# A change to a kernel

A Trainium2 kernel in raw Bass. Each change is traced through the code before it is run; then its result is given, and at the end why.

## The inputs

From the reference program:

~~~python
D_MODEL = 1024
BATCH = 1
SEQ = 256
DEPTH = 2
DEC_BATCH = 8
DEC_SEQ = 8
PAST_LEN = 2048
PAGE_SIZE = 128
GLA_HEADS = 4
GLA_DK = 64
GLA_DV = 128
GLA_RANK = 16
GLA_TAU = 16.0
GLA_CHUNK = 64
SB_HEADS = 4
SB_DIM = 64
SB_BLOCK = 128
SB_BIAS_INIT = -8.0
CONV_CH = 256
CONV_WIDTH = 31
D_FF = 2816
EPS = 1e-6
GLA_QK = GLA_HEADS * GLA_DK
GLA_V = GLA_HEADS * GLA_DV
SB_W = SB_HEADS * SB_DIM
MIX_WIDTH = GLA_V + SB_W + CONV_CH
IN_SIZES = (GLA_QK, GLA_QK, GLA_V, GLA_V, GLA_RANK, SB_W, SB_W, SB_W, 2 * CONV_CH)
IN_COLS = sum(IN_SIZES)
kernel_name = "hymba_gla_stickbreak_conformer_macaron_step"
_drawn_inputs = setup_inputs
def setup_inputs(seed: int = 0) -> dict:
    key = jax.random.key(seed)
    keys = jax.random.split(key, 32)
    f32 = jnp.float32
    nrm = lambda i, shape, scale: jax.random.normal(keys[i], shape, f32) * scale
    gain = lambda i, shape: 1.0 + 0.02 * jax.random.normal(keys[i], shape, f32)
    n_pages = PAST_LEN // PAGE_SIZE
    n_used = DEC_BATCH * n_pages
    n_pool = n_used + (n_used + 3) // 4
    page_table = jax.random.permutation(keys[4], n_pool)[:n_used].reshape(DEC_BATCH, n_pages).astype(jnp.int32)
    L, D, F = DEPTH, D_MODEL, D_FF
    return {
        'x_prompt': nrm(0, (BATCH, SEQ, D), 1.0),
        'x_sample': nrm(1, (DEC_BATCH, DEC_SEQ, D), 1.0),
        'cache_sb_k': nrm(2, (L, n_pool, PAGE_SIZE, SB_HEADS, SB_DIM), 1.0),
        'cache_sb_v': nrm(3, (L, n_pool, PAGE_SIZE, SB_HEADS, SB_DIM), 1.0),
        'page_table': page_table,
        'state_gla': nrm(5, (L, DEC_BATCH, GLA_HEADS, GLA_DK, GLA_DV), 1.0),
        'state_conv': nrm(6, (L, DEC_BATCH, CONV_WIDTH - 1, CONV_CH), 0.5),
        'ffn1_norm_pre': gain(7, (L, D)),
        'ffn1_norm_post': gain(8, (L, D)),
        'ffn1_w_gate': nrm(9, (L, D, F), D ** -0.5),
        'ffn1_w_up': nrm(10, (L, D, F), D ** -0.5),
        'ffn1_w_down': nrm(11, (L, F, D), F ** -0.5),
        'mix_norm_pre': gain(12, (L, D)),
        'mix_norm_post': gain(13, (L, D)),
        'w_in': nrm(14, (L, D, IN_COLS), D ** -0.5),
        'gla_w_a2': nrm(15, (L, GLA_RANK, GLA_QK), GLA_RANK ** -0.5),
        'gla_b_a': nrm(16, (L, GLA_QK), 0.1),
        'gla_norm': gain(17, (L, GLA_V)),
        'sb_bias': SB_BIAS_INIT + nrm(28, (L, SB_HEADS), 0.1),
        'conv_w': nrm(18, (L, CONV_WIDTH, CONV_CH), CONV_WIDTH ** -0.5),
        'conv_b': nrm(19, (L, CONV_CH), 0.02),
        'conv_norm_g': gain(20, (L, CONV_CH)),
        'conv_norm_b': nrm(21, (L, CONV_CH), 0.02),
        'w_out': nrm(22, (L, MIX_WIDTH, D), MIX_WIDTH ** -0.5),
        'ffn2_norm_pre': gain(23, (L, D)),
        'ffn2_norm_post': gain(24, (L, D)),
        'ffn2_w_gate': nrm(25, (L, D, F), D ** -0.5),
        'ffn2_w_up': nrm(26, (L, D, F), D ** -0.5),
        'ffn2_w_down': nrm(27, (L, F, D), F ** -0.5),
    }
def setup_inputs(seed=0):
    import zlib
    import numpy as np
    out = dict(_drawn_inputs(seed))
    spreads = {}
    factors = {'ffn1_norm_post': 2.881,
     'gla_norm': 14.361,
     'sb_bias': 8.0,
     'conv_norm_g': 16.857,
     'conv_norm_b': 16.859,
     'ffn2_norm_pre': 3.912,
     'ffn2_norm_post': 16.243,
     'mix_norm_post': 3.111}
    for name, (base, spread) in spreads.items():
        noise = np.random.default_rng([zlib.crc32(name.encode()), seed]).standard_normal(out[name].shape)
        drawn = base * np.exp(spread * noise) if base else spread * noise
        out[name] = __import__('jax').numpy.asarray(drawn.astype(out[name].dtype))
    for name, factor in factors.items():
        out[name] = (out[name] * factor).astype(out[name].dtype)
    return out
~~~

## The kernel

This version passes the check below. Parts that the changes do not touch are left out, as marked.

~~~python
from contextlib import ExitStack
import numpy as np
import concourse.bass as bass
from concourse import mybir
ALU = mybir.AluOpType
ACT = mybir.ActivationFunctionType
F32 = mybir.dt.float32
F32R = mybir.dt.float32r
U8 = mybir.dt.uint8
I32 = mybir.dt.int32
P = 128
D = 1024
# ... lines 13 to 65 left out
        n += a.shape[1]
        parts.append(full)
    put("ident", np.eye(P))
    put("mean_d", np.full((P, P), 1.0 / D))
    put("mean_dv", np.full((P, P), 1.0 / DV))
    put("mean_ch", np.full((P, P), 1.0 / 256))
    put("ones", np.ones((P, P)))
    put("from_here", (i[:, None] >= i[None, :]).astype(np.float32))
    seg = np.ones(T)
    seg[[0, P]] = 0
    seg[TP::DT] = 0
    put("gla_keep", np.tile(seg, (P, 1)))
    put("causal", np.where(i[:, None] < i[None, :], 0, NEG))
    b, t = i[:TS] // DT, i[:TS] % DT
    qbatch, qhead, qt_ = i // 32, i // DT % H, i % DT
    mask = [np.where((b[None, :] == G * g + qbatch[:, None]) & (t[None, :] < qt_[:, None]), 0, NEG) for g in range(DB // G)]
    put("new_mask", np.concatenate(mask, 1))
    put("head_of", (qhead[:, None] == np.arange(H)[None, :]).astype(np.float32))
    put("batch_of", (b[:, None] == np.arange(DB)[None, :]).astype(np.float32))
    put("eps", np.full((P, 1), EPS))
    level = np.zeros((P, 8, P), np.uint8)
    level[:, 0] = np.eye(P)
    for n_, w in enumerate(LEVELS):
        s, q = i[:, None], i[None, :]
        level[:, n_ + 1] = (s // (2 * w) == q // (2 * w)) & (s % (2 * w) < w) & (q % (2 * w) >= w)
    return np.concatenate(parts, 1), at, level.reshape(P, 8 * P)
CONST, AT, LEVEL = constants()
SEMAPHORES = """
wa2_cleared const_loaded x_loaded0 x_loaded1 x_stored x_turned x_placed pre_loaded pre_turned pre_placed par_loaded row_loaded state_loaded state_out st_out conv_out
w_loaded0 w_loaded1 w_loaded2 w_loaded3 w_loaded4 w_loaded5 w_loaded6 w_loaded7 w_hi w_lo w_used act_step dve_step par_turned par_placed
par_ready sq_ready sx_done x_mean f7_ready gate_r gt_ready r_ready h_hi h_lo v_turned v_placed x_ready gate_act gate_up gu_hi gu_lo f_ready
fsq_ready ss_done post_mean zin_act zin_dve glu_ready cleared cst_turned cst_placed rs_placed sk_turned sk_placed
cso_turned cso_placed loga_pre loga_x loga_neg loga_l b_ready qk_d qk_e qk_ready qk_used att_done rect_done gates_ready khat_d khat_e khat_ready
knat_turned knat_ready knm_ready s1_prod st_prod s1_ready s2_ready st_done o_prod o_sq o_mean o_r o_read o_done
conv_packed conv_y conv_mean conv_d conv_v conv_var conv_r conv_n conv_done
bq_ready qb_ready pz_prod pz_neg pz_l pz_sp pz_cum pz_lw pz_w po_done
zn_prod zn_neg zn_l zn_lw wn_ready wn_turned wn_placed
kn_loaded0 kn_loaded1 kx_turned kx_stored0 kx_stored1 kz_loaded ks_loaded0 ks_loaded1 kp_loaded0 kp_loaded1 vs_loaded0 vs_loaded1 vp_loaded0 vp_loaded1 kt_turned kt_copied kt_used
z_placed z_l lw_ready w_ready wt_turned wt_placed v_used po_prod oq_placed oq_turned so_done mix_hi mix_lo yf_turned yf_placed y7_placed yx_turned y_mean y_r y_placed
"""
def keys_loaded(l, it, parity):
    return 64 * (max(TURNED[l] - 1, 0) + sum(TURNED[l] <= i <= it and i % 2 == parity for i in range(ITS)))
def scored(l, it):
    return 2 * min(it + 1, TURNED[l]) + max(it + 1 - TURNED[l], 0)
def unit_of(l, it, b):
    return sum(ITS - n for n in TURNED[:l]) * G + (it - TURNED[l]) * G + b
def per_layer(l):
    n = dict(state_loaded=64, state_out=80, st_out=32, conv_out=48, cst_turned=1, cst_placed=4, rs_placed=2, cleared=9, zin_act=6,
             zin_dve=NIN - 6, glu_ready=2, loga_pre=1, loga_x=2, loga_neg=1, loga_l=1, b_ready=2, qk_d=7, qk_e=7, qk_ready=7, qk_used=12,
             att_done=20, rect_done=6, gates_ready=1, khat_d=2, khat_e=4, khat_ready=2, knat_turned=1, knat_ready=2, knm_ready=1,
             s1_prod=1, s1_ready=1, s2_ready=2, st_prod=4, st_done=16, o_prod=4, o_sq=4, o_mean=4, o_r=4, o_read=4, o_done=4, conv_packed=2,
             conv_y=1, conv_mean=1, conv_d=2, conv_v=2, conv_var=1, conv_r=1, conv_n=2, conv_done=2, bq_ready=1, qb_ready=4, pz_prod=1,
             pz_neg=3, pz_l=3, pz_sp=3, pz_cum=1, pz_lw=3, pz_w=3, po_prod=1, po_done=1, zn_prod=1, zn_neg=1, zn_l=1, zn_lw=1,
             wn_ready=1, wn_turned=1, wn_placed=1, sk_turned=1, sk_placed=2, cso_turned=1, cso_placed=2, v_turned=6, v_placed=18,
             kz_loaded=256 if TURNED[l] else 0, kp_loaded0=256 + 64 * max(TURNED[l] - 1, 0), kp_loaded1=256 + 64 * max(TURNED[l] - 1, 0),
             ks_loaded0=256 + keys_loaded(l, ITS, 0), ks_loaded1=256 + keys_loaded(l, ITS, 1),
             vs_loaded0=256, vs_loaded1=256, vp_loaded0=256, vp_loaded1=256,
             kt_turned=8 * TURNED[l], kt_copied=8 * TURNED[l], kt_used=scored(l, ITS - 1), z_placed=ITS, z_l=ITS, lw_ready=ITS, w_ready=ITS, wt_turned=ITS,
             wt_placed=ITS, v_used=2 * ITS, oq_placed=2, oq_turned=2, so_done=8, mix_hi=8, mix_lo=8)
    return n
def level_parts(n_):
    return n_ + 1 + min(n_ + 1, 4)
def level_copies(n_):
    return 2 * (min(n_ + 1, 6) + min(n_ + 1, 4))
def zin_done(at, m):
    if m < 13:
        return at("zin_dve", m + 1)
    return at("zin_act", m - 12) if m < 19 else at("zin_dve", m - 5)
def slots():
    slot = []
    for l in range(L):
        other = 4 * (l % 2)
        attn = 4 - other
        slot += [(u + other) % SLOTS for u in range(U_FFN)]
        slot += [attn + m if m < 4 else other + (m - 4) % 4 for m in range(NIN)]
        slot += [other + (n + 3) % 4 if n < 4 else attn + n - 4 for n in range(KD)]
        slot += [(u + other) % SLOTS for u in range(U_FFN)]
    return slot
SLOT = slots()
TURN = [SLOT[:u].count(SLOT[u]) for u in range(len(SLOT))]
# ... lines 146 to 156 stand in the diff
SCORE_BANK = (4, 2)
MEAN_BANK = (3, 5, 0, 1)
class Steps:
    def __init__(self, eng, own):
        self.eng, self.own, self.count, self.last = eng, own, {}, None
    def __call__(self, ins, sem=None):
        sem = self.own if sem is None else sem
        ins.then_inc(sem, 1)
        self.count[sem.name] = self.count.get(sem.name, 0) + 1
        self.last = (sem, self.count[sem.name])
        return ins
    def settle(self):
        self.eng.wait_ge(*self.last)
def splits(u):
    return u + 1 - sum(u >= l * U_END + U_IN + M_LR for l in range(L))
def tiles_of(u):
    v = u % U_END
    v = v - U_FFN2 if v >= U_FFN2 else v
    return DOWN[(v - 2 * FT) % 3][1] if 2 * FT <= v < U_FFN else KD
def build(nc, ins, outs):
    stack = ExitStack()
    top = [nc.sbuf_base + 31 & ~31]
    def sb(name, shape, dt=F32, at=None):
        size = int(np.prod(shape[1:])) * (1 if dt == U8 else 4)
        size = size + 31 & ~31
        where = top[0] if at is None else at[0]
        if at is None:
            top[0] += size
        else:
            at[0] += size
        return nc.alloc_sbuf_tensor_at(name, shape, dt, offset=where)
    const = sb("const", [P, CONST.shape[1]])
    level = sb("level", [P, 8, P], U8)
    xT = sb("xT", [P, KD, T])
    raw_at = top[0]
    raw = sb("raw", [P, SLOTS, 8, P])
    w_l = sb("w_l", [P, SLOTS, 8, P], F32R, at=[raw_at])
    w_at = top[0]
    w_h = sb("w_h", [P, SLOTS, 8, P], F32R)
    h_at = top[0]
    hh = sb("hh", [P, KD, T], F32R)
    hl = sb("hl", [P, KD, T], F32R)
    h_end = top[0]
    fT = sb("fT", [P, KD, T])
    sq_at = top[0]
    sq = sb("sq", [P, 2, T])
    ss_at = top[0]
    ss = sb("ss", [P, T])
    sx = sb("sx", [P, T])
    rs = sb("rs", [P, T])
    rln = sb("rln", [P, T])
    rsT = sb("rsT", [P, NT])
    ht_at = top[0]
    ht = sb("ht", [P, 2, T])
    par_all = sb("par_all", [P, L, NPAR])
    sbb_all = sb("sbb_all", [P, L, H])
    wa2_all = sb("wa2_all", [P, L, 256])
    pages = sb("pages", [1, DB * PAGES], I32)
    base = top[0]
    a = [base]
    guh = sb("guh", [P, FT, T], F32R, a)
    gul_at = a[0]
    gul = sb("gul", [P, FT, T], F32R, a)
    gul_end = a[0]
    sg = sb("sg", [P, 2, T], at=a)
    gt = sb("gt", [P, 2, T], at=a)
    gr = sb("gr", [P, 2, T], at=a)
    end_ffn = a[0]
    a = [base]
    qs = sb("qs", [P, 2, T], at=a)
    ks = sb("ks", [P, 2, T], at=a)
    svn = sb("svn", [P, NT, 256], at=a)
    ext = sb("ext", [P, 2, EXT], at=a)
    qb = sb("qb", [P, 2, DB * 32], at=a)
    bq = sb("bq", [P, 1], at=a)
    cso_p = sb("cso_p", [P, 256], at=[a[0]])
    zn = sb("zn", [P, DB // G, TS], at=a)
    tn = sb("tn", [P, DB // G, TS], at=a)
    sn = sb("sn", [P, DB // G, TS], at=a)
    wTn = sb("wTn", [P, DB // G, P], at=a)
# ... lines 237 to 297 left out
    sm = {name: stack.enter_context(nc.semaphore(name)) for name in SEMAPHORES.split()}
# ... lines 299 to 308 left out
    def all_stored(eng, l):
        if TURNED[l] < ITS:
            for half in range(2):
                eng.wait_ge(sm[f"kx_stored{half}"], 64 * (unit_of(l, ITS - 1, G - 1) + 1) // 2)
    def score_bank(l, it):
        return bank[4 if it < TURNED[l] else SCORE_BANK[it % 2]]
# ... lines 315 to 321 left out
    with nc.Block() as block:
        @block.sync
        def _(sp_):
# ... lines 325 to 331 left out
            def load(u, w, l, k0, c):
                slot, n = SLOT[u], tiles_of(u)
                if BEFORE[u] is not None:
                    sp_.wait_ge(sm["w_used"], BEFORE[u] + 1)
# ... lines 336 to 348 left out
            for l in range(L):
# ... lines 350 to 353 left out
                def load_in(m):
# ... lines 355 to 358 left out
                    sp_.wait_ge(sm["w_used"], BEFORE[u] + 1)
                    sp_.dma_start(raw[:, SLOT[u], 0, :].rearrange("p (k r) -> p k r", r=16), ins["w_in"][l, :, c:c + 16].rearrange("(k p) r -> p k r", p=P)).then_inc(w_loaded[SLOT[u]], 16)
                def keys(h):
                    if h % 2 == 0:
                        page_ids(sp_, ids, h // 2, (0, 1))
                    for b in (0, 1):
                        if h < 4:
                            sp_.wait_ge(sm["w_used"], U + U_IN + 4)
# ... lines 367 to 370 left out
                def keys_staged(it):
                    if it < 2:
                        sp_.wait_ge(sm["w_used"], U + U_IN + 4)
                    elif it < TURNED[l] + 2:
                        sp_.wait_ge(*at("kt_turned" if it % 2 == 0 else "kt_used", (8 if it % 2 == 0 else 2) * TURNED[l]))
# ... lines 376 to 381 left out
                def values(it):
                    page_ids(sp_, ids, it, (0, 1))
                    for half in range(2):
                        for b in (0, 1):
                            if it < 2 and TURNED[l] < ITS:
# ... lines 387 to 398 left out
                if TURNED[l]:
# ... lines 400 to 403 left out
                    keys_staged(1)
                load_in(8)
                load_in(9)
                for m in range(7, 20):
                    load_in(m + 3)
                    for h in range(4, 2 * TURNED[l]):
                        if SLOT_OF[h - 2] == m:
                            keys(h)
                    for it in range(max(TURNED[l], 2), ITS):
                        if m == (SCORED[l][it - 2] if it - 2 >= TURNED[l] else SLOT_OF[2 * TURNED[l] - 1] + it % 2):
                            keys_staged(it)
                for it in range(ITS):
                    values(it)
                    for n in {0: (0,), 1: (1, 2), 3: (3,)}.get(it, ()):
                        load(U + U_OUT + n, ins["w_out"], l, 0, n * P)
                sp_.wait_ge(*at("v_used", 2 * ITS - 2))
                for n in range(4, KD):
                    load(U + U_OUT + n, ins["w_out"], l, 0, n * P)
                ffn(U + U_FFN2, l, ins["ffn2_w_gate"], ins["ffn2_w_up"], ins["ffn2_w_down"])
            for g in range(2):
                c = slice(g * 512, (g + 1) * 512)
                for n in range(2):
                    sp_.wait_ge(sm["y_placed"], 3 * g + n + 1)
                    sp_.dma_start(outs["y_prompt"][0, n * P:(n + 1) * P, c], yt[:, n, c]).then_inc(sm["x_stored"], 16)
                sp_.wait_ge(sm["y_placed"], 3 * g + 3)
                sp_.dma_start(outs["y_sample"].rearrange("b t d -> (b t) d")[:, c], yt[TS:P, 2, c]).then_inc(sm["x_stored"], 16)
            sp_.wait_ge(sm["x_stored"], 96)
        @block.gpsimd
        def _(pool):
            pool.memset(wa2_all[:, :, :], 0.0).then_inc(sm["wa2_cleared"], 1)
            pool.wait_ge(sm["wa2_cleared"], 1)
            for l in range(L):
                for g in range(4):
                    pool.dma_start(wa2_all[32 * g:32 * g + 16, l, :], ins["gla_w_a2"][l]).then_inc(sm["row_loaded"], 16)
                pool.dma_start(sbb_all[:, l, :], ins["sb_bias"][l:l + 1].to_broadcast([P, H])).then_inc(sm["row_loaded"], 16)
            so = sm["state_out"]
            ids = [pool.alloc_register(f"pool_page{i}") for i in range(4 * G)]
            for l in range(L):
                U = l * U_END
                def at(name, n):
                    return sm[name], (per[name] if l else 0) + n
                def keys(h):
                    if h % 2 == 0:
                        page_ids(pool, ids, h // 2, (2, 3))
                    for i, b in enumerate((2, 3)):
                        if h < 4:
                            pool.wait_ge(sm["w_used"], U + U_IN + 4)
                        else:
                            pool.wait_ge(*at("kt_turned", 4 * (h - 2) + b + 1))
                        for j in range(2):
                            pool.dma_start(heads(kpg[l][:, h % 2, b, j, :]), page(pool, ids[4 * i + 2 * (h % 2) + j], ins["cache_sb_k"], l)).then_inc(sm[f"kp_loaded{h % 2}"], 16)
                def values(it):
                    page_ids(pool, ids, it, (2, 3))
                    for half in range(2):
                        for b in (2, 3):
                            if it < 2 and TURNED[l] < ITS:
                                pool.wait_ge(*at("kt_used", scored(l, ITS - 2 + it)))
                            elif it == 0:
                                pool.wait_ge(*at("kt_turned", 57 + 2 * b + half))
                            elif it == 1:
                                pool.wait_ge(*at("kt_used", 16))
                            else:
                                pool.wait_ge(*at("v_used", 2 * it - 3 + half))
                            for n in (2 * half, 2 * half + 1):
                                pool.dma_start(heads(vpg[l][it % 2][:, b, n, :]), page(pool, ids[4 * (b - 2) + n], ins["cache_sb_v"], l)).then_inc(sm[f"{'vp' if half else 'kp'}_loaded{it % 2}"], 16)
                def load_rows(g):
                    i = g - unit_of(l, TURNED[l], 0)
                    if g >= 2:
                        pool.wait_ge(sm["kx_turned"], g - 1)
                    page_ids(pool, ids, TURNED[l] + i // G, (i % G,))
                    for n in range(4):
                        pool.dma_start(kn_[32 * n:32 * n + 32, g % 2], quarter(pool, ids[n], ins["cache_sb_k"], l)).then_inc(sm[f"kn_loaded{g % 2}"], 16)
                def store_turned(g):
                    i = g - unit_of(l, TURNED[l], 0)
                    pool.wait_ge(sm["kx_turned"], g + 1)
                    for n in range(4):
                        pool.dma_start(turned_keys[l, TURNED[l] + i // G, i % G, :, :, n, :].rearrange("(r p) a s -> p a r s", p=32),
                                       kx_[32 * n:32 * n + 32, g % 2].rearrange("p (a r) s -> p a r s", a=2)).then_inc(sm[f"kx_stored{g % 2}"], 16)
                if l:
                    pool.wait_ge(sm["v_used"], l * per["v_used"])
                    pool.wait_ge(so, 80 * l)
                    pool.wait_ge(sm["conv_out"], 48 * l)
                else:
                    pool.wait_ge(sm["w_used"], 16)
                pool.wait_ge(sm["const_loaded"], 48)
                first, stop = unit_of(l, TURNED[l], 0), unit_of(l, ITS, 0)
                for g in range(first, min(first + 2, stop)):
                    load_rows(g)
                for g in range(first, stop):
                    store_turned(g)
                    if g + 2 < stop:
                        load_rows(g + 2)
                all_stored(pool, l)
                if TURNED[l]:
                    page_ids(pool, ids, 0, range(G))
                    for h in range(2):
                        for b in range(G):
                            for j in range(2):
                                pool.dma_start(heads(kpz[:, h, b, j, :]), page(pool, ids[4 * b + 2 * h + j], ins["cache_sb_k"], l)).then_inc(sm["kz_loaded"], 16)
                pool.wait_ge(sm["w_used"], U + U_IN)
                for p_ in range(2):
                    pool.dma_start(st[:, :, p_, :], ins["state_gla"][l, :, 2 * p_:2 * p_ + 2].rearrange("b h k v -> (h k) b v")).then_inc(sm["state_loaded"], 16)
                for g in range(2):
                    pool.dma_start(cst[0:4 * HALO, g, :], ins["state_conv"][l, 4 * g:4 * g + 4].rearrange("b k c -> (b k) c")).then_inc(sm["state_loaded"], 16)
                pool.memset(ext[:, 0, 0:HALO], 0.0).then_inc(sm["cleared"], 1)
                pool.wait_ge(*at("cleared", 1))
                pool.memset(ext[:, 1, 0:HALO], 0.0).then_inc(sm["cleared"], 1)
                pool.wait_ge(*at("cleared", 2))
                pool.memset(qb[:, :, :], 0.0).then_inc(sm["cleared"], 1)
                pool.wait_ge(*at("cleared", 3))
                pool.memset(att[:, :, :, :], 0.0).then_inc(sm["cleared"], 1)
                pool.wait_ge(*at("cleared", 4))
                pool.memset(qt[:, :, :, :], 0.0).then_inc(sm["cleared"], 1)
                pool.wait_ge(*at("cleared", 5))
                pool.memset(kt[:, :, :, :], 0.0).then_inc(sm["cleared"], 1)
                pool.wait_ge(*at("cleared", 6))
                pool.memset(wTn[:, :, :], 0.0).then_inc(sm["cleared"], 1)
                pool.wait_ge(*at("cleared", 7))
                pool.memset(gv[TS:P, 2, :], 0.0).then_inc(sm["cleared"], 1)
                pool.wait_ge(*at("cleared", 8))
                pool.memset(svn[TS:P, 2, :], 0.0).then_inc(sm["cleared"], 1)
                def store_rows(name, t):
                    pool.dma_start(outs["prompt_sb_" + name][l, 0].rearrange("(n p) h d -> p n (h d)", p=P), t[:, 0:2, :]).then_inc(so, 16)
                    pool.dma_start(outs["sample_sb_" + name][l].rearrange("b t h d -> (b t) (h d)"), t[0:TS, 2, :]).then_inc(so, 16)
                for h in range(2, 2 * ITS):
                    if h < 2 * TURNED[l]:
                        keys(h)
                    if h == 8:
                        pool.wait_ge(*at("sk_placed", 2))
                        store_rows("k", skn)
                    if h == 10:
                        pool.wait_ge(*at("cso_placed", 2))
                        pool.dma_start(outs["prompt_conv_state"][l, 0], cso_p[0:HALO, :]).then_inc(sm["conv_out"], 16)
                        for g in range(2):
                            pool.dma_start(outs["sample_conv_state"][l, 4 * g:4 * g + 4].rearrange("b k c -> (b k) c"), cso[0:4 * HALO, g, :]).then_inc(sm["conv_out"], 16)
                    if h == 13:
                        pool.wait_ge(*at("v_placed", 6))
                        store_rows("v", svn)
                for it in range(ITS):
                    values(it)
                pool.wait_ge(*at("s2_ready", 2))
                pool.dma_start(outs["prompt_gla_state"][l, 0].rearrange("(p h) k v -> (h k) p v", p=2), s2[:, :, :]).then_inc(so, 16)
                pool.wait_ge(*at("st_done", 16))
                for p_ in range(2):
                    pool.dma_start(outs["sample_gla_state"][l, :, 2 * p_:2 * p_ + 2].rearrange("b h k v -> (h k) b v"), st[:, :, p_, :]).then_inc(sm["st_out"], 16)
            pool.wait_ge(sm["conv_out"], 48 * L)
            pool.wait_ge(so, 80 * L)
            pool.wait_ge(sm["st_out"], 32 * L)
        @block.tensor
        def _(pe):
            for j in range(KD):
                if j % 4 == 0:
                    pe.wait_ge(sm[f"x_loaded{j // 4}"], 48 if j == 0 else 32)
                if j >= 4:
                    pe.wait_ge(sm["x_placed"], j - 3)
                for n in range(NT):
                    rows = P if n < 2 else TS
                    ins_ = pe.transpose(bank[j % 4][:, n * P:n * P + rows], xn[0:rows, n, j * P:(j + 1) * P],
                                        cst_("ident", rows, rows))
                ins_.then_inc(sm["x_turned"], 1)
                if j == 1:
                    pe.wait_ge(sm["pre_loaded"], 16)
                    pe.transpose(bank[7][:, 256:264], parn[0:8, 0, :], cst_("ident", 8, 8)).then_inc(sm["pre_turned"], 1)
            def unit(u, out, rhs_h, rhs_l, k0=0, tiles=KD, part=None):
                slot, n = SLOT[u], tiles_of(u)
                pe.wait_ge(sm["w_lo"], u + 1)
                for k in part or range(n):
# ... lines 571 to 574 left out
                if k == n - 1:
                    last.then_inc(sm["w_used"], 1)
            def first_entry(banks):
                for q, b_ in enumerate(banks):
# ... lines 579 to 595 left out
                    last.then_inc(sm["w_used"], 1)
            def entry(u0, M, banks):
                for k in range(KD):
# ... lines 599 to 606 left out
                    for q, b_ in enumerate(banks):
                        last = pe.matmul(b_[:, 0:T], w_h[:, SLOT[u0 + q], k, :], hl[:, k, :], start=False, stop=(k == KD - 1))
                        if k == KD - 1:
                            last.then_inc(sm["w_used"], 1)
# ... lines 611 to 666 left out
            def ffn(k2, M, U0):
                g0 = FT * k2
# ... lines 669 to 672 left out
                for i in range(1, FT // 2):
                    for t in range(2):
                        if i >= 2:
                            pe.wait_ge(sm["gate_r"], g0 + 2 * (i - 2) + t + 1)
                        if k2 % 2 and i == t == 1:
                            pe.wait_ge(sm["st_done"], 16 * (k2 // 2) + 16)
                        if k2 % 2 and i == 1 and t == 0:
                            pe.wait_ge(sm["st_done"], 16 * (k2 // 2) + 8)
                        unit(U0 + 4 * i + 2 * t, ffn_bank(i, 2 * t)[:, 0:T], hh, hl)
                        if i == 1 and t == 0:
# ... lines 683 to 685 left out
                            if k2 % 2:
                                pe.wait_ge(sm["st_done"], 16 * (k2 // 2) + 12)
# ... lines 688 to 693 left out
                if k2 == 2 * L - 1:
# ... lines 695 to 729 left out
            for l in range(L):
# ... lines 731 to 826 left out
                def scores_staged(it):
# ... lines 828 to 831 left out
                    if it - 2 >= TURNED[l]:
                        pe.wait_ge(*at("z_placed", it - 1))
                    elif TURNED[l] and it % 2 == 0:
                        pe.wait_ge(*at("z_placed", it))
                    elif TURNED[l]:
                        pe.wait_ge(*at("kt_copied", 8 * TURNED[l]))
# ... lines 838 to 910 left out
                def values(it):
                    pe.wait_ge(*at("wt_placed", it + 1))
                    for j in range(4):
                        if j % 2 == 0:
                            if j == 0:
                                pe.wait_ge(*at(f"ks_loaded{it % 2}", keys_loaded(l, ITS, it % 2) + 64 * (it // 2 + 1)))
                                pe.wait_ge(*at(f"kp_loaded{it % 2}", 64 * max(TURNED[l] - 1, 0) + 64 * (it // 2 + 1)))
# ... lines 918 to 925 left out
                def gate_rows(u, out, part):
# ... lines 927 to 931 left out
                    if k == KD - 1:
                        last.then_inc(sm["w_used"], 1)
                entry(U + U_IN, M1, [in_bank(m) for m in range(4)])
                for m in range(4, NIN):
# ... lines 936 to 945 left out
                    hs = TURNS[l].get(m, (2 * ITS,))
                    h, last_h = hs[0], hs[-1]
                    if h < 2 * TURNED[l]:
                        turn_keys(h, (0, 1))
                    if m in TURNS[l] and 0 < h <= 2 * TURNED[l]:
                        scores(h - 1)
                    if m in SCORES_AT[l]:
                        scores_staged(SCORES_AT[l][m])
# ... lines 954 to 972 left out
                    if last_h < 2 * TURNED[l]:
# ... lines 974 to 1022 left out
                def out_part(first, stop, units=range(4)):
                    for i in range(first, stop):
                        k = MIX_ORDER[i]
                        pe.wait_ge(*at("mix_lo", i + 1))
                        for n in units:
# ... lines 1028 to 1033 left out
                            if i == KD - 1:
                                last.then_inc(sm["w_used"], 1)
# ... lines 1036 to 1040 left out
                if TURNED[l]:
                    pe.wait_ge(*at("kt_copied", 8 * TURNED[l]))
# ... lines 1043 to 1135 left out
        def _(act):
# ... lines 1137 to 1153 left out
            def evac_f(N, n, u, b_):
                act.wait_ge(sm["w_used"], u + 1)
# ... lines 1156 to 1207 left out
            def ffn(k2, M, U0):
                g0 = FT * k2
# ... lines 1210 to 1213 left out
                if k2 % 2:
                    act.wait_ge(sm["state_out"], (k2 + 1) // 2 * per["state_out"])
                    act.wait_ge(sm["conv_out"], (k2 + 1) // 2 * per["conv_out"])
# ... lines 1217 to 1229 left out
                for n in range(KD):
# ... lines 1231 to 1233 left out
                    evac_f(M, n, Ud + 3 * n + 2, bank[n % 4 if k2 < 2 * L - 1 else n % 2])
                if k2 < 2 * L - 1:
                    post_norm(M)
            exp_ln()
            for l in range(L):
# ... lines 1239 to 1316 left out
                for m in range(7, NIN):
                    what = UNITS_IN[m][0]
                    for h in TURNS[l].get(m, (None,)):
                        turning = h is not None and h < 2 * TURNED[l]
                        it = SCORES_AT[l].get(m) if h is None or h % 2 or h < 2 else h // 2 - 1
# ... lines 1322 to 1327 left out
                        if h is None or h == TURNS[l][m][0]:
# ... lines 1329 to 1344 left out
                    for it in WEIGHTS_AT[l].get(m, ()):
# ... lines 1346 to 1386 left out
                    if what in ("gv", "sv"):
                        act.wait_ge(sm["w_used"], U + U_IN + m + 1)
                        A(nsa(fT[:, 4 + (m + 1) % 2, :], in_bank(m)[:, 0:T], ACT.Copy), sm["zin_act"])
                act.wait_ge(*at("knat_turned", 1))
                act.wait_ge(sm["w_used"], U + U_IN + NIN)
# ... lines 1392 to 1467 left out
        def _(dve):
# ... lines 1469 to 1507 left out
                    dve.wait_ge(*done)
                    V(dve.tensor_tensor(xT[:, j, :], xT[:, j, :], ht[:, j % 2, :], ALU.add), sm["x_ready"])
                g0 = par_all[:, N // 3, 24 + 8 * (N % 3):25 + 8 * (N % 3)]
                dve.wait_ge(sm["f_ready"], 7 * N + 7)
                for half, c in enumerate((slice(0, T // 2), slice(T // 2, T))):
                    dve.wait_ge(sm["r_ready"], 3 * N + 2 + half)
                    V(dve.scalar_tensor_tensor(ht[:, 0, c], fT[:, 0, c], g0, rs[:, c], ALU.mult, ALU.mult))
                    V.settle()
                    V(dve.tensor_tensor(xT[:, 0, c], xT[:, 0, c], ht[:, 0, c], ALU.add), sm["x_ready"])
                add(1, term(1))
                for j in range(2, KD):
                    dve.wait_ge(sm["x_ready"], 9 * N + j)
                    done = term(j)
                    if more:
                        h_lo(N + 1, j - 2)
                    add(j, done)
                if more:
                    h_lo(N + 1, KD - 2)
                    h_lo(N + 1, KD - 1)
            def new_states(l, pairs):
                for pair in pairs:
                    dve.wait_ge(sm["st_prod"], l * per["st_prod"] + STATE_ORDER.index(pair) + 1)
                    for b in (2 * pair, 2 * pair + 1):
                        for p_ in range(2):
                            c0 = (b % 2) * 256 + p_ * DV
                            V(dve.scalar_tensor_tensor(st[:, b, p_, :], st[:, b, p_, :], aend[:, p_, 2 + b:3 + b], bank[S_BANK[pair]][:, c0:c0 + DV], ALU.mult, ALU.add), sm["st_done"])
            def settle_in(M, u0):
                if M % 3 == 2:
                    new_states(M // 3, (1,))
                    lo(u0 + 4)
                    new_states(M // 3, (3,))
                    lo(u0 + 5)
                    new_states(M // 3, (2,))
                    sum_squares(M)
                    lo(u0 + 6)
                    lo(u0 + 7)
                else:
                    sum_squares(M)
                    for q in range(5, 8):
                        lo(u0 + q)
                dve.wait_ge(sm["r_ready"], 3 * M + 1)
            staged = [0]
            def stage_keys(k2, units):
                stop = (unit_of(0, ITS, 0), unit_of(0, ITS, 0) + 16, unit_of(1, ITS, 0), 0)[k2]
                for _ in range(units):
                    g = staged[0]
                    if g >= stop:
                        return
                    dve.wait_ge(sm[f"kn_loaded{g % 2}"], 64 * (g // 2 + 1))
                    if g >= 2:
                        dve.wait_ge(sm[f"kx_stored{g % 2}"], 64 * (g // 2))
                    V(dve.transpose(kx_[:, g % 2].rearrange("p c (j s) -> p j c s", s=32), kn_[:, g % 2].rearrange("p j (c d) -> p j c d", d=32)), sm["kx_turned"])
                    staged[0] += 1
            def ffn(k2, M, U0):
                g0 = FT * k2
                settle_in(M, U0)
                if k2 % 2:
                    dve.wait_ge(sm["state_out"], (k2 + 1) // 2 * per["state_out"])
                    dve.wait_ge(sm["conv_out"], (k2 + 1) // 2 * per["conv_out"])
                for i in range(FT // 2):
                    for t in range(2):
                        nxt = [U0 + 4 * i + 2 * t + m + LEAD for m in range(2)]
                        dve.wait_ge(sm["w_used"], U0 + 4 * i + 2 * t + 1)
                        if i:
                            dve.wait_ge(sm["gate_act"], g0 + 2 * i + t - 1)
                        V(dve.tensor_tensor(gr[:, t, :], ffn_bank(i, 2 * t)[:, 0:T], rs[:, :], ALU.mult), sm["gate_r"])
                        if i == 0:
                            nxt = [U0 + 8, U0 + 9]
                        if i or t == 0:
                            lo(nxt[0])
                        dve.wait_ge(sm["w_used"], U0 + 4 * i + 2 * t + 2)
                        dve.wait_ge(sm["gate_act"], g0 + 2 * i + t + 1)
                        if i:
                            dve.wait_ge(sm["gu_lo"], g0 + 2 * i + t - 1)
                        V(dve.tensor_tensor(gt[:, t, :], sg[:, t, :], ffn_bank(i, 2 * t + 1)[:, 0:T], ALU.mult), sm["gate_up"])
                        V.settle()
                        V(dve.tensor_tensor(gt[:, t, :], gt[:, t, :], rs[:, :], ALU.mult), sm["gt_ready"])
                        if i or t == 0:
                            lo(nxt[1])
                        dve.wait_ge(sm["gu_hi"], g0 + 2 * i + t + 1)
                        if k2 % 2 and i == 5 and t == 0:
                            dve.wait_ge(sm["st_out"], (k2 + 1) // 2 * per["st_out"])
                        V(dve.tensor_tensor(gul[:, 2 * i + t, :], gt[:, t, :], guh[:, 2 * i + t, :].bitcast(F32), ALU.subtract), sm["gu_lo"])
                        if i and t == 0:
                            stage_keys(k2, 1)
                Ud = U0 + 2 * FT
                for n in range(KD):
                    for m in range(3):
                        if 3 * n + m + LEAD < 3 * KD + 5:
                            lo(Ud + 3 * n + m + LEAD)
                    if n < KD - 2:
                        stage_keys(k2, 1)
                    if 0 < n < KD - 1:
                        add_square(M, n)
                    if k2 == 2 * L - 1 and n in (2, 4, 6):
                        a_, b_ = (bank[4], bank[5]) if n == 4 else (bank[2], bank[3])
                        dve.wait_ge(sm["yf_turned"], n // 2)
                        V(dve.tensor_copy(yt[:, 0:2, (n - 2) * P:n * P], a_[:, :].rearrange("p (t c) -> p t c", t=2)), sm["yf_placed"])
                        V(dve.tensor_copy(yt[TS:P, 2, (n - 2) * P:n * P], b_[TS:P, 0:2 * P]), sm["yf_placed"])
                    if k2 == 2 * L - 1 and n == 7:
                        dve.wait_ge(sm["yf_turned"], 4)
                        V(dve.tensor_copy(yt[:, 0:2, 6 * P:7 * P], bank[4][:, 0:2 * P].rearrange("p (t c) -> p t c", t=2)), sm["yf_placed"])
                        V(dve.tensor_copy(yt[TS:P, 2, 6 * P:7 * P], bank[4][TS:P, 2 * P:3 * P]), sm["yf_placed"])
                if k2 < 2 * L - 1:
                    post_norm(M, bank[3])
            def place_x(j):
                dve.wait_ge(sm["x_turned"], j + 1)
                V(dve.tensor_copy(xT[:, j, :], bank[j % 4][:, 0:T]), sm["x_placed"])
            place_x(0)
            place_x(1)
            dve.wait_ge(sm["pre_turned"], 1)
            V(dve.tensor_copy(par_all[:, 0, 0:8], bank[7][:, 256:264]), sm["pre_placed"])
            dve.wait_ge(sm["pre_placed"], 1)
            place_x(2)
            place_x(3)
            h_lo(0, 0)
            place_x(4)
            h_lo(0, 1)
            lo(0)
            place_x(5)
            h_lo(0, 2)
            place_x(6)
            h_lo(0, 3)
            place_x(7)
            for j in range(4, KD):
                h_lo(0, j)
            lo(1)
            lo(2)
            dve.wait_ge(sm["par_turned"], 1)
            turned = bank[7][:, 0:L * P].rearrange("p (l c) -> p l c", l=L)
            V(dve.tensor_copy(par_all[:, 0, 8:], turned[:, 0, 8:NPAR]), sm["par_placed"])
            V(dve.tensor_copy(par_all[:, 1, :], turned[:, 1, 0:NPAR]), sm["par_placed"])
            dve.wait_ge(sm["par_placed"], 2)
            for c in (24, 40):
                V(dve.tensor_scalar(par_all[:, :, c:c + 8], par_all[:, :, c:c + 8], 0.5, None, ALU.mult), sm["par_ready"] if c == 40 else None)
            lo(3)
            lo(4)
            for l in range(L):
                U = l * U_END
                M1 = 3 * l + 1
                sbb = sbb_all[:, l, :]
                def at(name, n):
                    return sm[name], (per[name] if l else 0) + n
                def par(name, c):
                    return par_all[:, l, PAR[name] + c:PAR[name] + c + 1]
                ffn(2 * l, 3 * l, U)
                settle_in(M1, U + U_IN)
                tapped = {}
                def conv(k):
                    if k == 0:
                        V.settle()
                    for c in range(2):
                        v = ext[:, c, HALO + TP:].rearrange("p (b t) -> p b t", b=DB)[:, :, k:k + DT]
                        for n, (out, x) in enumerate(((yT[:, c, 0:TP], ext[:, c, k:k + TP]),
                                       (yT[:, c, TP:T].rearrange("p (b t) -> p b t", b=DB), v))):
                            if k == 0:
                                V(dve.tensor_scalar(out, x, par("conv_w", c), par("conv_b", c), ALU.mult, ALU.add))
                            else:
                                dve.wait_ge(*tapped[c, n])
                                V(dve.scalar_tensor_tensor(out, x, par("conv_w", 2 * k + c), out, ALU.mult, ALU.add),
                                  sm["conv_y"] if k == TAPS - 1 and c == n == 1 else None)
                            tapped[c, n] = V.last
                def blocks(t, w, half=None):
                    if w <= 4:
                        v = t.rearrange("p a (n t) -> p (a n) t", t=2 * w)
                        return v if half is None else v[:, :, half * w:half * w + w]
                    v = t[:, :, 0:TP].rearrange("p a (n t) -> p a n t", t=2 * w)
# ... lines 1675 to 1699 left out
                def scaled_in(m):
                    what, c, _ = UNITS_IN[m]
                    dve.wait_ge(sm["w_used"], U + U_IN + m + 1)
# ... lines 1703 to 1731 left out
                for m in range(7, NIN):
# ... lines 1733 to 1796 left out
                    for h in TURNS[l].get(m, ()):
                        if h >= 2 and h % 2 == 0:
                            log_weights(h // 2 - 1)
                    if m in SCORES_AT[l]:
                        log_weights(SCORES_AT[l][m])
# ... lines 1802 to 1934 left out
~~~

## The check

Each version is built for the chip and then run in the instruction-level simulator with its race detector on. The run must end, and the outputs must be finite and agree with the reference within bounds. A version can fail by a data race, a semaphore race, a deadlock, NaN or inf, wrong values, a read of memory that it has not written, or a refusal by the build. The simulator fills memory that was never written with NaN and refuses most reads of bytes that still belong to an earlier tile. The race detector takes semaphore waits and drains, with what follows from them, as order. Queue order serves between TensorE's matmuls and transposes, except in the row-tile case below; on another engine it does not order a compute instruction's write after an earlier compute instruction's read, whatever the distance. It also counts as data races, when nothing orders them, two engines on one PSUM bank and 32-partition quadrant, reads included; two matmuls from different row tiles of one tiling mode into one bank and quadrant; and two Pool instructions in which different Q7 cores both read or both write the same 16 partitions, the cores being counted from each operand's start partition. A wait on an engine's compute instruction covers its earlier compute instructions. Most reads of SBUF or PSUM bytes last written under another tensor's name are refused, padding included.

## Change 1, to the kernel above

~~~diff
--- before.py
+++ after.py
@@ -146,11 +146,10 @@
 BEFORE = [max((v for v in range(u) if SLOT[v] == SLOT[u]), default=None) for u in range(len(SLOT))]
 TAPS_EARLY = {14: 1, 15: 1, 16: 1, 17: 1, 18: 1, 19: 1}
 TAPS_LATE = {9: 2, 10: 2, 11: 2, 12: 1, 13: 1, 14: 2, 16: 2, 18: 2, 19: 1, 20: 3, 21: 2, 22: 2}
-TURNED = (8, 0)
-TURNS = ({7: (0,), 8: (1,), 9: (2,), 10: (3, 4), 11: (5,), 12: (6, 7), 13: (8,), 14: (9,), 15: (10,), 16: (11,), 17: (12,), 18: (13,),
-          19: (14,), 20: (15,), 21: (16,), 22: (17,)}, {})
-SCORES_AT = ({}, {9: 0, 10: 1, 12: 2, 13: 3, 15: 4, 17: 5, 19: 6, 21: 7})
-WEIGHTS_AT = ({14: (2, 3), 16: (1, 4), 18: (0, 5), 20: (6,)}, {14: (2, 3), 16: (1, 4), 18: (0, 5), 20: (6,)})
+TURNED = (4, 0)
+TURNS = ({7: (0,), 8: (1,), 9: (2,), 10: (3,), 11: (4,), 12: (5,), 13: (6,), 14: (7,), 15: (8,)}, {})
+SCORES_AT = ({16: 4, 18: 5, 20: 6, 21: 7}, {9: 0, 10: 1, 12: 2, 13: 3, 15: 4, 17: 5, 19: 6, 21: 7})
+WEIGHTS_AT = ({15: (0,), 16: (1, 2), 18: (3,), 19: (4,), 20: (5,)}, {14: (2, 3), 16: (1, 4), 18: (0, 5), 20: (6,)})
 KEYS_EARLY = ((0,), ())
 SLOT_OF = {h: m for m, hs in TURNS[0].items() for h in hs}
 SCORED = [{it: m for m, it in at.items()} for at in SCORES_AT]
~~~

### Trace

1. The diff, line by line.
 - `TURNED` goes (8, 0) to (4, 0). It feeds `unit_of`, `keys_loaded`, `scored`, `per_layer`, `all_stored`, the Pool loads of `kn_` and stores of `kx_`, and the DVE's `stage_keys`.
 - `TURNS[0]` ends at h = 8, at m = 15. `SCORES_AT[0]` gains its 4..7 at m = 16, 18, 20, 21. `WEIGHTS_AT[0]` is moved. Between them they feed the layer 0 loops of PE, ACT, DVE and SP.

2. Unit counts under the new `TURNED`. ITS is 8 (layer 1 schedules its 0..7) and G is 4, from `range(G)` and batches (0,1), (2,3).
 - `unit_of(0, 4, 0)` = 0, `unit_of(0, 8, 0)` = 16, and `unit_of(1, 8, 0)` = 16 + 32 = 48.
 - Layer 0 previously had no staged units; it now has g = 0..15, and layer 1 has 16..47.
 - `all_stored` for layer 0 waits for 64*16//2 = 512 per half. Eight units per half at 64 each give 512, so that count agrees.

3. Staging stops in `stage_keys`: `stop` is (16, 32, 48, 0) for k2 = 0..3, where it was (0, 16, 32, 0). Calls per ffn are i = 1..10 at t = 0, ten of them, plus n = 0..5, six more. That is 16, so the budget fits. What changes is that k2 = 0 now stages; formerly `if g >= stop: return` left at once.

4. SP schedule for layer 0.
 - `SLOT_OF[7]` = 14, so `keys_staged(4)` falls at m = 14 and `keys_staged(5)` at 15. `SCORED[0][4]` = 16 and `SCORED[0][5]` = 18 place its 6 and 7.
 - `keys(4..7)` go to m = 9..12. Every lookup exists.
 - h = 8 gives `scores(7)` on PE and `log_weights(3)` on DVE; its 4..7 follow from `SCORES_AT`. The ACT handling of weights is left out.

5. Question: can the first staged unit get its rows in the first ffn? DVE, k2 = 0, U0 = 0, i = 1, t = 0 reaches `if i and t == 0: stage_keys(k2, 1)`. With g = 0 < 16 it executes `dve.wait_ge(sm[f"kn_loaded{g % 2}"], 64 * (g // 2 + 1))`, so `kn_loaded0` >= 64.
 - Only `load_rows` on Pool raises `kn_loaded`. For layer 0, Pool first runs `else: pool.wait_ge(sm["w_used"], 16)`. Sixteen `w_used` increments mean weight units 0..15 consumed, one per unit, as `w_used >= u + 1` shows elsewhere.

6. How far can PE get while DVE stands there? `unit` begins with `pe.wait_ge(sm["w_lo"], u + 1)`. The DVE's printed `lo` calls are:
 - 0 to 4 before the layer loop;
 - 5, 6, 7 in `settle_in`, since M = 0 takes the else branch;
 - 8 and 9 at i = 0, t = 0, and none at i = 0, t = 1;
 - 4 + LEAD and 5 + LEAD at i = 1, t = 0. LEAD's value is not printed, but an unbroken sequence makes it 6, giving units 10 and 11.
 With that value `w_lo` is 12, unit 12 is blocked, and `w_used` stops at 12.

7. LEAD is inferred in step 6, so a bound without it is needed. In PE's ffn, `if i >= 2: pe.wait_ge(sm["gate_r"], g0 + 2 * (i - 2) + t + 1)`. Unit 14 is i = 3, t = 1 and waits for `gate_r` >= 4.
 - DVE raises `gate_r` once per (i, t): 1 and 2 at i = 0, 3 at i = 1, t = 0. The fourth belongs to i = 1, t = 1, after the blocked `stage_keys`.
 - Unit 14 therefore cannot start, `w_used` stays at 14 or less, and 16 is unreachable whatever LEAD is.

8. The cycle is DVE on `kn_loaded0`, Pool on `w_used` 16, PE on `gate_r` 4 (or `w_lo` sooner), which only DVE raises. The Trainium skill's overview has each engine run its own instruction stream and meet the others only through semaphores, so a stuck DVE wait holds everything behind it. Could another path load `kn_`? The Pool block calls `load_rows` only after that wait, and no other printed code raises the `kn_loaded` names. The loop stays closed on every schedule.

9. Layer 1 for comparison: its first staging waits on `v_used`, `state_out` and `conv_out` of layer 0, all independent of the ffn2 gate loop's progress except through work already issued. The cycle belongs to k2 = 0 alone. `kn_` and `kx_` placement is left out, so aliasing with early buffers cannot be judged; the hang precedes any such access.

10. Weighing: the cycle in steps 5 to 8 is certain and comes in the first ffn, before any moved score or weight runs. The counts in steps 2 to 4 hold. The forecast is a deadlock.

Verdict before the run: it deadlocks (chance of passing: 3 in 100).

### Result

The version deadlocked.

~~~text
DeadlockException: Deadlock detected!
simulate(): machine quiescent with 41 timeline(s) still parked — deadlock:
  core 0 I-16093: parked on SemWait { wait: SyncWait { sync_type: semaphore, id: 136, ant_name: Some("gate_r"), wait_mode: sem_ge_imm, wait_value: Some(4), wait_reg: None }, receive_overhead_ns: 4 }
  core 0 I-174: parked on SemWait { wait: SyncWait { sync_type: semaphore, id: 126, ant_name: Some("w_used"), wait_mode: sem_ge_imm, wait_value: Some(13), wait_reg: None }, receive_overhead_ns: 0 }
  core 0 I-18330: parked on SemWait { wait: SyncWait { sync_type: semaphore, id: 218, ant_name: Some("kn_loaded0"), wait_mode: sem_ge_imm, wait_value: Some(64), wait_reg: None }, receive_overhead_ns: 7 }
  core 0 I-2247: parked on SemWait { wait: SyncWait { sync_type: semaphore, id: 126, ant_name: Some("w_used"), wait_mode: sem_ge_imm, wait_value: Some(16), wait_reg: None }, receive_overhead_ns: 8 }
  core 0 I-6054: parked on SemWait { wait: SyncWait { sync_type: semaphore, id: 125, ant_name: Some("w_lo"), wait_mode: sem_ge_imm, wait_value: Some(13), wait_reg: None }, receive_overhead_ns: 29 }
[cut]
~~~

## Trying a fix

Steps 5 to 8 already found the fault. In the message, `kn_loaded0` 64 is the DVE's first `stage_keys`, `w_used` 16 is Pool's wait before `load_rows`, and `w_lo` 13 is PE blocked at unit 12. The repair tried here is to let Pool pass on a count of at most 12.

~~~diff
--- before.py
+++ after.py
@@ -484,5 +484,5 @@
                     pool.wait_ge(sm["conv_out"], 48 * l)
                 else:
-                    pool.wait_ge(sm["w_used"], 16)
+                    pool.wait_ge(sm["w_used"], 12)
                 pool.wait_ge(sm["const_loaded"], 48)
                 first, stop = unit_of(l, TURNED[l], 0), unit_of(l, ITS, 0)
~~~

Before its first staging wait DVE has raised `w_lo` to 12, so PE can use units 0 to 11 and Pool passes. Later units need only `kx_turned` and `kx_stored`, which Pool and DVE raise in turn. The count still comes after the input and parameter transposes. The risks are unprinted: placement of `kn_` and `kx_` over something used until unit 15, or a layer 0 slip in the mixed turned and staged schedule, never run so far. Passing is roughly even. Chance of passing: 57 in 100.

The patched version deadlocked.

~~~text
DeadlockException: Deadlock detected!
simulate(): machine quiescent with 7 timeline(s) still parked — deadlock:
  Core 0: PE waits for ACT, ACT waits for PE.
  Core 0: PE is stuck at I-9059 (EventSemaphore, just before kernel.py:902): w_ready (Sem238) is 7 and must be >= 8. ACT I-17633 (Activation, kernel.py:1310) would add 1, but comes 487 instructions after I-16800, where ACT is stuck; 7 more instructions would add to it.
  Core 0: ACT is stuck at I-16800 (Activation, kernel.py:1313): wt_turned (Sem239) is 7 and must be >= 8. PE I-9063 (Matmult, kernel.py:902) would add 1, but comes 4 instructions after I-9059, where PE is stuck; 8 more instructions would add to it.
[cut]
~~~

### A second try, on top of the first

The run shows the first fault gone: the staging deadlock of the first ffn no longer appears, and another one that it hid now shows. `w_ready` is 7 and must be 8, and `per_layer` gives `w_ready=ITS`, eight per layer. ACT has 1 + 7 = 8 raising instructions left, likely all for layer 1, so layer 0 gave only seven. The old layer 0 `WEIGHTS_AT` names 0 to 6, seven iterations, and the last likely follows the m loop. The change's row names only 0 to 5, so 6 is missing. PE then waits for an eighth weight, while ACT waits for `wt_turned` 8, PE's transpose of it. A repair has to restore 6 after DVE's `log_weights(6)`, which `SCORES_AT` puts at m = 20. The place m = 21 follows it by one, as 6 at 20 followed scores at 19 before.

~~~diff
--- before.py
+++ after.py
@@ -150,5 +150,5 @@
 TURNS = ({7: (0,), 8: (1,), 9: (2,), 10: (3,), 11: (4,), 12: (5,), 13: (6,), 14: (7,), 15: (8,)}, {})
 SCORES_AT = ({16: 4, 18: 5, 20: 6, 21: 7}, {9: 0, 10: 1, 12: 2, 13: 3, 15: 4, 17: 5, 19: 6, 21: 7})
-WEIGHTS_AT = ({15: (0,), 16: (1, 2), 18: (3,), 19: (4,), 20: (5,)}, {14: (2, 3), 16: (1, 4), 18: (0, 5), 20: (6,)})
+WEIGHTS_AT = ({15: (0,), 16: (1, 2), 18: (3,), 19: (4,), 20: (5,), 21: (6,)}, {14: (2, 3), 16: (1, 4), 18: (0, 5), 20: (6,)})
 KEYS_EARLY = ((0,), ())
 SLOT_OF = {h: m for m, hs in TURNS[0].items() for h in hs}
~~~

With 6 named at m = 21, layer 0 raises `w_ready` eight times, so PE can turn the last weights and ACT can place them. The weights of 6 follow their log weights by one unit, as iterations 4 and 5 of layer 1 do, so no new cycle is expected. No race was reported up to the second deadlock, deep in layer 0. The remaining risk is in the values, in layer 1 staging, or in left-out lines that assume a fixed place for 6. Chance of passing: 77 in 100.

The patched version passed the check.

The last run confirms both edits together: the check passes with `TURNED` (4, 0) kept, and the patched version was not run on a chip. The patch cures both faults and gives up no part of the change. The first hunk, run alone, cleared only the first deadlock; the second was never tested alone. Try 1's "need only `kx_turned` and `kx_stored`" is false: the DVE also waits for `kn_loaded0` or `kn_loaded1`. Try 2 guessed, marked as likely, that the last weights follow the m loop. The ACT lines that raise `w_ready` are left out, so its count of seven for layer 0 rests on the message and on the pass, not on printed code.

## Why change 1 failed

The rule of the first fault is that of the code's own waits: a gate in front of a producer may count only work that can finish while the consumer still waits for that producer. In the passing kernel the Pool wait was harmless, because `stage_keys` returned at once for k2 = 0. The 12 of the patched wait is the most that PE reaches before the first staging, so it has no slack.

The rule of the second is that a table which hands out a layer's iterations, taken with the code that does the rest, has to produce each of them once, since `per_layer` counts `ITS` of `w_ready`. The old row named 0 to 6; that left-out code outside the table does the eighth is inferred.

A chip would hang too: the Trainium skill's page on debugging hangs lists an unsatisfiable set of semaphore waits as a cause.

The trace in hindsight. The forecast was right. Steps 5 to 8 decided it, and the message settles the doubt over LEAD: a park on `w_lo` 13 confirms the 12 of step 6, a figure step 6 inferred. Step 7's bound of 14 also holds, though PE stopped earlier, at unit 12.

Step 1's "`WEIGHTS_AT[0]` is moved" is false: the old entry lists iterations 0 to 6, the new one only 0 to 5. The first try's run reached that omission and deadlocked on it; the patched version adds `21: (6,)`, which brings iteration 6 back. Step 4 left the ACT handling of weights open, so the trace missed this second deadlock. Step 9 left the placement of `kn_` and `kx_` open; the patched version passed with the earlier loads.

To carry over. When a schedule table makes a formerly skipped wait run in an earlier phase, find the producer's own start gate and count whether the waiting engine's already issued work lets that gate open. Also compare the entries of each rewritten table with the old ones.
